# A change to a kernel

A Trainium2 kernel in raw Bass for eight cores. Each change is traced through the code before it is run; then its result is given, and at the end why.

## The inputs

From the reference program:

~~~python
D_MODEL = 1024
BATCH = 8
SEQ = 4096
DEPTH = 2
PLE_DIM = 256
N_MIXERS = 2
N_GLA_LAYERS = (DEPTH + 1) // 2
N_SWA_LAYERS = DEPTH // 2
GLA_HEADS = 4
GLA_DK = D_MODEL // 2 // GLA_HEADS
GLA_DV = D_MODEL // GLA_HEADS
GLA_LOWRANK = 16
GLA_TAU = 16.0
GLA_CHUNK = 64
GLA_IN_COLS = 2 * GLA_HEADS * GLA_DK + 2 * GLA_HEADS * GLA_DV + GLA_LOWRANK
SWA_HEAD_DIM = 64
SWA_Q_HEADS = D_MODEL // SWA_HEAD_DIM
SWA_KV_HEADS = 4
SWA_WINDOW = 128
SWA_BLOCK = 128
SWA_IN_COLS = (SWA_Q_HEADS + 2 * SWA_KV_HEADS) * SWA_HEAD_DIM
D_FF = 4 * D_MODEL
DEEPNORM_ALPHA = (2.0 * DEPTH) ** 0.25
DEEPNORM_BETA = (8.0 * DEPTH) ** -0.25
LN_EPS = 1e-5
RMS_EPS = 1e-5
kernel_name = 'hybrid_gla_swa_sink_deepnorm'
def setup_inputs(seed: int = 0) -> dict:
    key = jax.random.key(seed)
    ks = jax.random.split(key, 22)
    nrm = jax.random.normal
    f32 = jnp.float32
    D = D_MODEL
    x = nrm(ks[0], (BATCH, SEQ, D), f32)
    p = nrm(ks[1], (DEPTH, BATCH, SEQ, PLE_DIM), f32)
    gla_w_in = nrm(ks[2], (N_GLA_LAYERS, D, GLA_IN_COLS), f32) * D ** -0.5
    gla_w_gk_up = nrm(ks[3], (N_GLA_LAYERS, GLA_LOWRANK, GLA_HEADS * GLA_DK), f32) * GLA_LOWRANK ** -0.5
    gla_b_gk = 0.1 * nrm(ks[4], (N_GLA_LAYERS, GLA_HEADS * GLA_DK), f32)
    gla_norm_g = 1.0 + 0.02 * nrm(ks[5], (N_GLA_LAYERS, GLA_DV), f32)
    gla_w_out = nrm(ks[6], (N_GLA_LAYERS, GLA_HEADS * GLA_DV, D), f32) * (GLA_HEADS * GLA_DV) ** -0.5 * DEEPNORM_BETA
    swa_w_qkv = nrm(ks[7], (N_SWA_LAYERS, D, SWA_IN_COLS), f32) * D ** -0.5
    swa_b_qkv = 0.02 * nrm(ks[8], (N_SWA_LAYERS, SWA_IN_COLS), f32)
    swa_sinks = 0.5 * nrm(ks[9], (N_SWA_LAYERS, SWA_Q_HEADS), f32)
    swa_w_out = nrm(ks[10], (N_SWA_LAYERS, SWA_Q_HEADS * SWA_HEAD_DIM, D), f32) * (SWA_Q_HEADS * SWA_HEAD_DIM) ** -0.5 * DEEPNORM_BETA
    swa_b_out = 0.02 * nrm(ks[11], (N_SWA_LAYERS, D), f32)
    mlp_w_up = nrm(ks[12], (DEPTH, D, D_FF), f32) * D ** -0.5
    mlp_w_down = nrm(ks[13], (DEPTH, D_FF, D), f32) * D_FF ** -0.5 * DEEPNORM_BETA
    ln1_g = 1.0 + 0.02 * nrm(ks[14], (DEPTH, D), f32)
    ln1_b = 0.02 * nrm(ks[15], (DEPTH, D), f32)
    ln2_g = 1.0 + 0.02 * nrm(ks[16], (DEPTH, D), f32)
    ln2_b = 0.02 * nrm(ks[17], (DEPTH, D), f32)
    ple_w_proj = nrm(ks[18], (DEPTH, PLE_DIM, D), f32) * PLE_DIM ** -0.5
    ple_w_gate = nrm(ks[19], (DEPTH, D, D), f32) * D ** -0.5
    ple_b_gate = 0.02 * nrm(ks[20], (DEPTH, D), f32)
    return {'x': x, 'p': p,
            'gla_w_in': gla_w_in, 'gla_w_gk_up': gla_w_gk_up, 'gla_b_gk': gla_b_gk,
            'gla_norm_g': gla_norm_g, 'gla_w_out': gla_w_out,
            'swa_w_qkv': swa_w_qkv, 'swa_b_qkv': swa_b_qkv, 'swa_sinks': swa_sinks,
            'swa_w_out': swa_w_out, 'swa_b_out': swa_b_out,
            'mlp_w_up': mlp_w_up, 'mlp_w_down': mlp_w_down,
            'ln1_g': ln1_g, 'ln1_b': ln1_b, 'ln2_g': ln2_g, 'ln2_b': ln2_b,
            'ple_w_proj': ple_w_proj, 'ple_w_gate': ple_w_gate, 'ple_b_gate': ple_b_gate}
~~~

## The kernel

This version passes the check below. Parts that the changes do not touch are left out, as marked.

~~~python
from contextlib import ExitStack
import numpy as np
import concourse.bass as bass
import concourse.mybir as mybir
from concourse.bass_utils import run_bass_kernel_spmd
F32 = mybir.dt.float32
BF16 = mybir.dt.bfloat16
AF = mybir.ActivationFunctionType
ALU = mybir.AluOpType
D = 1024
SEQ = 4096
NB = 8
G = 512
NT = G // 128
NG = SEQ // G
NJ = 2 * NG
UW = 4096
ALPHA = float((2.0 * 2) ** 0.25)
LN_EPS = 1e-5
RMS_EPS = 1e-5
GLA_TAU = 16.0
HALF_LN = -0.6931471805599453
QSCALE = float(128 ** -0.5)
SLOTS = 7
def _fm(W):
    K, M = W.shape
    kc, mc = K // 128, M // 128
    return np.ascontiguousarray(W.reshape(kc, 128, mc, 128).transpose(1, 2, 0, 3)).reshape(128, mc * kc * 128)
def _tm(W, width):
    K, M = W.shape
    kc, nh = K // 128, M // width
    return np.ascontiguousarray(W.reshape(kc, 128, nh, width).transpose(1, 2, 0, 3)).reshape(128, nh * kc * width)
def _hperm():
    cols = []
    for c in range(2):
        for j in range(4):
            for hd in (8 * c + j, 8 * c + 4 + j):
                cols.extend(range(hd * 64, hd * 64 + 64))
    return np.array(cols)
# ... lines 40 to 43 left out
UNITS = (L0_UNITS, L1_UNITS)
NU = L0_N + L1_N
SM_BGK, SM_BQ, SM_BK, SM_SNK, SM_ROW, SM_LNC = 0, 4, 12, 14, 22, 278
SM_W = SM_LNC + 64
# ... lines 48 to 51 left out
    hp = _hperm()
# ... lines 53 to 64 left out
    wpj = np.stack([_tm(f(inp["ple_w_proj"][l]), 512) for l in range(2)])
# ... lines 66 to 86 left out
def prep_core(x, p):
    T = x.shape[0]
    ng = T // G
    xt = np.ascontiguousarray(x.reshape(ng, G, 8, 128).transpose(0, 3, 2, 1)).reshape(ng, 128, 8 * G)
    pt = np.ascontiguousarray(p.reshape(2, ng, G, 2, 128).transpose(0, 1, 4, 3, 2)).reshape(2, ng, 128, 2 * G)
    return dict(x=np.ascontiguousarray(x), xt=xt, pt=pt)
def layer_of(j):
    return j // NG
def group_of(j):
    return j % NG
def on_act(kind, *key):
    if kind == "up":
        return key[1] % 4 != 3
    if kind == "tr":
        return key[2] % 2 == 1
    if kind == "nrm":
        return key[2] % 2 == 0
    if kind in ("v", "hp"):
        return key[1] % 2 == 0
    return key[1] % 2 == 1
HALVED = ("up", "tr", "nrm", "v", "hp", "hc", "ot")
def mlp_steps(j):
    out = [[("up", j, m)] for m in range(32)]
    for half in range(2):
        for uu in range(4):
            for t in range(NT):
                out.append([("dn", j, half, uu, t)])
    for t in range(1, NT):
        out[-NT + t].append(("rst", j, 2, t - 1))
    out[-2].append(("nrm", j, 2, 0))
    out[-1].append(("nrm", j, 2, 1))
    return out
def post_steps(j):
    out = [(("rst", j, 2, 3), 0), (("nrm", j, 2, 2), 0), (("nrm", j, 2, 3), 0)]
    for q in range(4):
        out.append((("tr", j, 2, q), 0.5 if q else 3.0))
        out.append((("res", j, 2, q), 0))
    late = []
    for t in range(NT):
        for half in range(2):
            out.append((("gt", j, t, half), 0.7 if t + half else 1.2))
            out += late
            late = [(("gb", j, t, half), 0)]
            if half and layer_of(j) == 0:
                late.append((("hc", j, t), 0))
            if half and layer_of(j) == 0 and t:
                out.append((("hp", j, t - 1), 0.3))
    out += late
    if j + 1 < NJ:
        out.append((("lp", j + 1), 0))
    if layer_of(j) == 0:
        out.append((("hp", j, NT - 1), 1.0))
    return out
def tail_steps(j, last_half):
    out = last_half
    out += [(("res", j, 1, 0), 0), (("nrm", j, 1, 3), 0), (("res", j, 1, 1), 0)]
    out += [(("tr", j, 1, q), 0.5 if q else 2.0) for q in range(4)]
    out += [(("res", j, 1, 2), 0), (("res", j, 1, 3), 0)]
    return out
def wo_steps(j, t):
    out = [(("wo", j, t, 0), 0.7), (("wo", j, t, 1), 0.7)]
    if t:
        out.insert(1, (("nrm", j, 1, t - 1), 0))
    out.append((("rst", j, 1, t), 0))
    return out
def pre0_steps(j):
# ... lines 153 to 160 left out
    out.append((("lh", j), 0))
    late = []
    for half in range(2):
        for t in range(NT):
            out += [(("ra", j, t, half), 0.6)] + late
            late = [(("rb", j, t, half), 0)]
    out += [(("kt", j, 0), 0), (("ab", j, 0), 1.0)] + late + [(("kh", j, 0), 1.0)]
    for t in range(NT):
        out += [(("c1", j, t), 1.2), (("c2", j, t), 0)]
        if t + 1 < NT:
            out += [(("kt", j, t + 1), 0), (("ab", j, t + 1), 1.2), (("kh", j, t + 1), 1.2)]
        else:
            out += [(("none",), 1.5)]
        out.append((("og", j, t), 0))
        if t:
            out += wo_steps(j, t - 1)
        out.append((("ot", j, t), 1.0 if t else 2.0))
    last = wo_steps(j, NT - 1)
    last[0] = (last[0][0], 1.5)
    return tail_steps(j, out + last)
def pre1_steps(j):
    out = [(("lh", j), 0)]
    out += [(("q1", j, cc), 0.6) for cc in range(8)]
    out += [(("k1", j, m), 0.6) for m in range(2)]
    out += [(("v1", j, t), 0.5) for t in range(NT)]
    out += [(("bo", j, t), 0) for t in range(NT)]
    nu = 2 * NT
    for u in range(nu + 1):
        if u < nu:
            out.append((("sc", j, u, 0), 0.9))
        if u >= 2:
            out.append((("vc", j, u - 2), 0))
        if u:
            out += [(("va", j, u - 1), 1.2), (("vb", j, u - 1), 0)]
        if u < nu:
            out.append((("sc", j, u, 1), 0.9))
        if u >= 4 and u % 2 == 0:
            if u == nu:
                out.append((("vc", j, nu - 1), 0))
            out += wo_steps(j, u // 2 - 2)
    out.append((("kv", j), 0))
    last = wo_steps(j, NT - 1)
    return tail_steps(j, out + last)
def woven(main, side, ahead):
    total = sum(gap for _, gap in side)
    rate = (len(main) - ahead) / total if total else 0
    out, at, due = [], 0, 0.0
    for step, gap in side:
# ... lines 209 to 216 left out
def pre_steps(j):
    return pre0_steps(j) if layer_of(j) == 0 else pre1_steps(j)
def whole_order():
    out = [("lx", 0), ("lx", 1)] + [s for s, _ in pre0_steps(0)]
    at = out.index(("v", 0, 2, 1))
    out.insert(at, ("lp", 0))
    casts = 0
    for j in range(NJ):
        side = []
        if j:
            side.append((("lx", j + 1), 0))
            side += post_steps(j - 1)
        if j + 1 < NJ:
            side += pre_steps(j + 1)
        else:
            side = side[1:]
        main = mlp_steps(j)
        if 2 <= j < 7:
            for at in (4, 16, 28, 40, 52):
                if casts < L1_N:
                    main[at].append(("bg", casts))
                    casts += 1
        out += woven(main, side, 3)
    assert casts == L1_N
    return out + [s for s, _ in post_steps(NJ - 1)]
def unit_of(step):
    kind, j = step[0], step[1] if len(step) > 1 else None
# ... lines 244 to 251 left out
    if kind in ("q", "k"):
# ... lines 253 to 259 left out
    if kind in ("k1", "v1"):
        return j, "kv0"
    return None
def block_id(unit):
    j, name = unit
    return UNITS[layer_of(j)][name.rstrip("0123456789")] + int(name.lstrip("abcdefghijklmnopqrstuvwxyz")) + (L0_N if layer_of(j) else 0)
def ring_plan(order):
    first, last = {}, {}
    for i, step in enumerate(order):
# ... lines 269 to 282 left out
    def __init__(self):
        self.value = {}
    def __call__(self, name, n):
        if n <= self.value.get(name, 0):
            return False
        self.value[name] = n
        return True
PE_SEMS = ["up", "dn", "tr", "gt", "pj", "hp", "gkl", "da", "v", "q", "k", "ra", "ab", "kh", "c1", "c2", "ot", "wo", "q1", "k1", "v1", "sc", "va"]
DVE_SEMS = ["ini", "up", "dn", "bst", "mv", "nmr", "nrm", "tr", "gt", "pj", "gb", "hc", "hp", "gkl", "db", "v", "q", "k", "rb", "ab", "sb", "sf", "og", "ot",
            "wo", "q1", "v1", "sc", "vd", "vc", "car"]
ACT_SEMS = ["ini", "relu", "up", "lnv", "rst", "nrm", "tr", "res", "gt", "hc", "hp", "da1", "da", "dx", "db", "v", "ra", "kt", "kh", "ssq", "lns", "c1", "ot", "k1", "sc", "vl", "vb"]
POOL_SEMS = ["ini", "rm", "res", "dc", "rb", "bo", "sc", "kv"]
def build_nc():
    order = whole_order()
    place, behind, first = ring_plan(order)
    first_at = {}
    for u, i in first.items():
# ... lines 300 to 316 left out
    def stores_before(u):
        return stored[u]
    number, count = {}, {}
    for step in order:
        names = [step]
        if step[0] in HALVED:
# ... lines 323 to 326 left out
    def N(kind, *key):
        return number.get((kind,) + key, 0)
    def evicted(kind, *key):
        if on_act(kind, *key):
            return "act_" + kind, N(kind + "A", *key)
        return "dve_" + kind, N(kind + "D", *key)
    dn_number = {}
    for step in order:
        if step[0] == "dn" and step[3] == 3:
            dn_number[step[1], step[2], step[4]] = len(dn_number) + 1
    def dn_count(j, half, t):
        return dn_number[j, half, t]
    lnr_uses = []
    for step in order:
# ... lines 341 to 346 left out
    x_d = nc.dram_tensor("x", [SEQ, D], F32, kind="ExternalInput").ap()
    xt_d = nc.dram_tensor("xt", [NG, 128, 8 * G], F32, kind="ExternalInput").ap()
    pt_d = nc.dram_tensor("pt", [2, NG, 128, 2 * G], F32, kind="ExternalInput").ap()
    ws_d = nc.dram_tensor("ws", [NU, 128, UW], F32, kind="ExternalInput").ap()
    wpj_d = nc.dram_tensor("wpj", [2, 128, 2048], F32, kind="ExternalInput").ap()
    lnr_d = nc.dram_tensor("lnr", [4, 128, 2 * D], F32, kind="ExternalInput").ap()
    bor_d = nc.dram_tensor("bor", [128, D], F32, kind="ExternalInput").ap()
    wgl_d = nc.dram_tensor("wgl", [128, 128], F32, kind="ExternalInput").ap()
    wgu_d = nc.dram_tensor("wgu", [16, 512], F32, kind="ExternalInput").ap()
    sm_d = nc.dram_tensor("small", [128, SM_W + 256], F32, kind="ExternalInput").ap()
    bgr_d = nc.dram_tensor("bgr", [128, 2 * D], F32, kind="ExternalInput").ap()
    y_d = nc.dram_tensor("y", [SEQ, D], F32, kind="ExternalOutput").ap()
    wsb_d = nc.dram_tensor("wsb", [NU, 128, UW], BF16).ap()
    h1_d = nc.dram_tensor("hmid", [SEQ, D], F32).ap()
    xt1_d = nc.dram_tensor("xtmid", [NG, 128, 8 * G], BF16).ap()
    bos_d = nc.dram_tensor("bos", [128, D], F32).ap()
    st = ExitStack()
    with st:
        def sb(name, shape, dt):
            return st.enter_context(nc.sbuf_tensor(name, shape, dt))
        h_tok = [sb(f"h{c}", [128, NT, D], F32) for c in range(2)]
        xT = [sb(f"xT{c}", [128, 8, G], BF16) for c in range(2)]
        NAR = 32
# ... lines 370 to 376 left out
        S_f = carry[:, 0:2048].bitcast(F32).rearrange("p (h e) -> p h e", h=4)
        S_b = carry[:, 2048:3072].rearrange("p (h e) -> p h e", h=4)
        kT = carry[:, 0:1280].rearrange("p (m t) -> p m t", m=2)
        v_sb = carry[:, 1280:3200].rearrange("p (t e) -> p t e", t=NT + 1)
        pT = sb("pT", [128, 2, G], BF16)
        wpj = sb("wpj_sb", [128, 2048], BF16)
# ... lines 383 to 391 left out
        mv = [sb(f"mv{c}", [128, NT, 2], F32) for c in range(2)]
        bst = [sb(f"bst{c}", [128, NT, 12], F32) for c in range(2)]
        lnv = [sb(f"lnv{c}", [128, NT], F32) for c in range(2)]
        rstd = [sb(f"rstd{c}", [128, NT], F32) for c in range(2)]
        nmr = [sb(f"nmr{c}", [128, NT], F32) for c in range(2)]
        ebl = sb("ebl", [128, 4, NT], F32)
        ssq = sb("ssq", [128, 4], F32)
        lns = sb("lns", [128, 4], F32)
        rinv = sb("rinv", [128, 4], F32)
        ps = [st.enter_context(nc.psum_tensor(f"ps{i}", [128, 512], F32)) for i in range(8)]
        psb = [p_[:].bitcast(BF16) for p_ in ps]
        S = {}
        for e, kinds in (("pe", PE_SEMS), ("dve", DVE_SEMS), ("act", ACT_SEMS), ("pool", POOL_SEMS)):
            for k in kinds:
                S[f"{e}_{k}"] = st.enter_context(nc.semaphore(f"{e}_{k}"))
# ... lines 407 to 409 left out
        for n in dma_names:
            S[n] = st.enter_context(nc.semaphore(n))
        A_Q, A_K, A_V, A_G, A_X, A_KH, A_KHT, A_A, A_OG, A_S, A_P = 0, 4, 8, 16, 24, 24, 26, 28, 30, 16, 8
        def blk(c, i, n=1):
            return ar[c][:, i * 512:(i + n) * 512]
        def xin(c, kc):
            return blk(c, A_X + kc)
        def gate(c, t):
            return blk(c, A_G + 2 * t, 2)
        def p_blk(c, u, kt, hl):
            return blk(c, A_P + (u % 4) * 4 + kt * 2 + hl)
        def heads(ap):
            return ap.rearrange("p (j i) -> p j i", j=4)
        def slot_of(step):
            return ring[place[unit_of(step)]]
        def load_of(step):
            return landed[unit_of(step)]
        def chain(j):
            return j % 2
        def ln_col(j, w):
            return SM_LNC + layer_of(j) * 32 + (w - 1) * 16
        def half_of(i):
            return slice(i * 512, (i + 1) * 512)
        def tile_of(t):
            return slice(t * 128, (t + 1) * 128)
        side = {}
        turn = 0
        for step in order:
            k = step[0]
            if k in ("tr", "hp", "gkl", "da", "v", "q", "k", "ra", "q1", "k1", "v1"):
                side[step] = 4 + turn % 4
                turn += 1
            elif k == "gt":
                turn += turn % 2
                side[step] = 4 + turn % 4
                turn += 2
            elif k in ("ab", "ot"):
                side[step] = 6
            elif k == "kh":
                side[step] = 7
            elif k in ("c1", "sc"):
                side[step] = 4
# ... lines 452 to 455 left out
        def bank_of(step):
            if step[0] == "up":
                return step[2] % 4
            if step[0] == "dn":
                return step[4]
            return side[step]
        def input_ready(j):
            return ("lx" if layer_of(j) == 0 else "lm") + str(chain(j)), 16 * (group_of(j) // 2 + 1)
        def hid_ready(j, m):
            return (("act_up", N("upA", j, m)), ("dve_up", N("upD", j, m)))
        def rows_ready(j, t):
            return f"lh{chain(j)}{t}", 16 * (j // 2 + 1)
        def normed(j, w):
            return N("trA", j, w, 3), N("trD", j, w, 2)
        last_gt = lambda j: N("gt", j, NT - 1, 1)
        with nc.Block() as block:
            @block.tensor
            def _(pe):
                due = Reached()
                empty = {b: ("dve_ini", 0) for b in range(8)}
                for step in order:
# ... lines 477 to 529 left out
                    elif kind == "gt":
# ... lines 531 to 538 left out
                        if due("dve_tr", d):
                            pe.wait_ge(S["dve_tr"], d)
                        for kc in range(8):
                            ins = pe.matmul(ps[b][:], lhsT=xT[c][:, kc, tile_of(t)], rhs=wt[:, half_of(kc)], start=(kc == 0), stop=(kc == 7))
                        ins.then_inc(S["pe_gt"], 1)
                        empty[b] = ("dve_gt", N(*step))
                        name, n = empty[b + 1]
                        if due(name, n):
                            pe.wait_ge(S[name], n)
                        if due("wpj", 16 * (layer_of(j) + 1)):
                            pe.wait_ge(S["wpj"], 16 * (layer_of(j) + 1))
                        if due("pT", 16 * N("lp", j)):
                            pe.wait_ge(S["pT"], 16 * N("lp", j))
                        for k2 in range(2):
                            ins = pe.matmul(ps[b + 1][:], lhsT=pT[:, k2, tile_of(t)], rhs=wpj[:, half_of(half * 2 + k2)], start=(k2 == 0), stop=(k2 == 1))
                        ins.then_inc(S["pe_pj"], 1)
                        empty[b + 1] = ("dve_pj", N("gb", j, t, half))
                    elif kind == "hp":
                        _, j, t = step
                        b = bank_of(step)
                        name, n = empty[b]
                        if due(name, n):
                            pe.wait_ge(S[name], n)
# ... lines 562 to 637 left out
                    elif kind == "kh":
# ... lines 639 to 645 left out
                        if due("act_kt", N("kt", j, t)):
                            pe.wait_ge(S["act_kt"], N("kt", j, t))
                        for hd in range(4):
                            ins = pe.transpose(psb[b][:, tile_of(hd)], blk(c, A_KHT + t % 2)[:, tile_of(hd)], identb[:])
                        ins.then_inc(S["pe_kh"], 1)
                        empty[b] = ("act_kh", N(*step))
                    elif kind == "c1":
                        _, j, t = step
                        c, b0 = chain(j), bank_of(step)
                        if due("dve_ab", N("ab", j, t)):
                            pe.wait_ge(S["dve_ab"], N("ab", j, t))
                        name, n = evicted("v", j, t, 1)
                        if due(name, n):
                            pe.wait_ge(S[name], n)
                        if due("dve_ini", 2):
                            pe.wait_ge(S["dve_ini"], 2)
                        if due("dve_sb", N(*step) - 1):
                            pe.wait_ge(S["dve_sb"], N(*step) - 1)
                        for half in range(2):
                            b = b0 + half
                            name, n = empty[b]
                            if due(name, n):
                                pe.wait_ge(S[name], n)
                            for q_ in range(2):
# ... lines 670 to 675 left out
                    elif kind == "c2":
                        _, j, t = step
                        c, b0 = chain(j), bank_of(step)
                        if due("act_kh", N("kh", j, t)):
                            pe.wait_ge(S["act_kh"], N("kh", j, t))
                        for half in range(2):
                            b = b0 + half
# ... lines 683 to 794 left out
            def _(dve):
# ... lines 796 to 803 left out
                dve.tensor_scalar(out=nbgk[:], in0=small[:, SM_BGK:SM_BGK + 4], scalar1=-1.0, scalar2=None, op0=ALU.mult).then_inc(S["dve_ini"], 1)
                xnb_free = {t: ("pe_tr", 0) for t in range(NT)}
                halves = 0
                for step in order:
# ... lines 808 to 832 left out
                    elif kind == "nrm":
# ... lines 834 to 838 left out
                        if not on_act(*step):
                            name, n = xnb_free[t]
                            if due(name, n):
                                dve.wait_ge(S[name], n)
                            dve.tensor_scalar(out=xnb[:, t, :], in0=h_tok[c][:, t, :], scalar1=mv[c][:, t, 0:1], scalar2=rstd[c][:, t:t + 1], op0=ALU.subtract, op1=ALU.mult).then_inc(S["dve_nrm"], 1)
                        xnb_free[t] = ("pe_tr", N("tr", j, w, 3))
                    elif kind == "tr" and not on_act(*step):
# ... lines 846 to 855 left out
                    elif kind == "gt":
# ... lines 857 to 859 left out
                        if due("bgb", 16 * (layer_of(j) + 1)):
                            dve.wait_ge(S["bgb"], 16 * (layer_of(j) + 1))
                        if due("pe_gt", N(*step)):
                            dve.wait_ge(S["pe_gt"], N(*step))
                        if t >= 2 and due("dve_gb", N("gb", j, t - 2, half)):
                            dve.wait_ge(S["dve_gb"], N("gb", j, t - 2, half))
                        dve.tensor_tensor(out=sg[:], in0=ps[b][:], in1=bgb[:, half_of(half)], op=ALU.add).then_inc(S["dve_gt"], 1)
                    elif kind == "gb":
                        _, j, t, half = step
                        c, b = chain(j), bank_of(("gt", j, t, half)) + 1
                        sg = fbuf[(t * 2 + half) % 4]
                        hs = h_tok[c][:, t, half_of(half)]
                        if due("act_gt", N("gt", j, t, half)):
                            dve.wait_ge(S["act_gt"], N("gt", j, t, half))
                        if due("pe_pj", N("gt", j, t, half)):
                            dve.wait_ge(S["pe_pj"], N("gt", j, t, half))
                        dve.scalar_tensor_tensor(out=sg[:], in0=sg[:], scalar=1.0, in1=ps[b][:], op0=ALU.add, op1=ALU.mult).then_inc(S["dve_pj"], 1)
                        if due("pool_res", N("res", j, 2, t)):
                            dve.wait_ge(S["pool_res"], N("res", j, 2, t))
                        if due("dve_pj", N(*step)):
                            dve.wait_ge(S["dve_pj"], N(*step))
                        dve.scalar_tensor_tensor(out=hs, in0=sg[:], scalar=0.5, in1=hs, op0=ALU.mult, op1=ALU.add).then_inc(S["dve_gb"], 1)
                    elif kind == "hc":
                        _, j, t = step
                        if not on_act(*step):
                            if due("dve_gb", N("gb", j, t, 1)):
                                dve.wait_ge(S["dve_gb"], N("gb", j, t, 1))
                            name, n = xnb_free[t]
                            if due(name, n):
# ... lines 889 to 891 left out
                    elif kind == "hp" and not on_act(*step):
                        _, j, t = step
                        b = bank_of(step)
                        if due("pe_hp", N(*step)):
                            dve.wait_ge(S["pe_hp"], N(*step))
                        dve.tensor_copy(out=xT[chain(j)][:, :, tile_of(t)], in_=psb[b].rearrange("p (k i) -> p k i", k=8)).then_inc(S["dve_hp"], 1)
                    elif kind == "gkl":
                        _, j = step
# ... lines 900 to 902 left out
                    elif kind == "db":
                        _, j, hd = step
                        X, E = fbuf[(hd % 2) * 2], fbuf[(hd % 2) * 2 + 1]
# ... lines 906 to 915 left out
                    elif kind == "q":
# ... lines 917 to 919 left out
                        if due("pe_q", N(*step)):
                            dve.wait_ge(S["pe_q"], N(*step))
                        dve.scalar_tensor_tensor(out=blk(chain(j), A_Q + hd), in0=ps[bank_of(step)][:], scalar=QSCALE, in1=fbuf[(hd % 2) * 2 + 1][:], op0=ALU.mult, op1=ALU.mult).then_inc(S["dve_q"], 1)
                    elif kind == "k":
                        _, j, hd = step
                        if due("pe_k", N(*step)):
                            dve.wait_ge(S["pe_k"], N(*step))
                        dve.tensor_tensor(out=blk(chain(j), A_K + hd), in0=ps[bank_of(step)][:], in1=fbuf[(hd % 2) * 2][:], op=ALU.mult).then_inc(S["dve_k"], 1)
                    elif kind == "rb":
                        _, j, t, half = step
                        sg = fbuf[(half * NT + t) % 4]
                        if due("act_ra", N("ra", j, t, half)):
                            dve.wait_ge(S["act_ra"], N("ra", j, t, half))
                        dve.scalar_tensor_tensor(out=sg[:], in0=sg[:], scalar=1.0, in1=ps[bank_of(("ra", j, t, half))][:], op0=ALU.add, op1=ALU.mult).then_inc(S["dve_rb"], 1)
                    elif kind == "ab":
                        _, j, t = step
                        if due("pool_ini", 2):
                            dve.wait_ge(S["pool_ini"], 2)
                        if due("pe_ab", N(*step)):
                            dve.wait_ge(S["pe_ab"], N(*step))
                        dve.tensor_tensor(out=heads(blk(chain(j), A_A + t % 2)), in0=heads(ps[bank_of(step)][:]), in1=mask2[:, 1:2, :].broadcast_to([128, 4, 128]), op=ALU.mult).then_inc(S["dve_ab"], 1)
                    elif kind == "c2":
                        _, j, t = step
# ... lines 943 to 945 left out
                        if due("pool_dc", N("dc", j, 3)):
                            dve.wait_ge(S["pool_dc"], N("dc", j, 3))
                        if due("dve_ini", 2):
                            dve.wait_ge(S["dve_ini"], 2)
                        if due("dve_sf", 2 * N(*step) - 2):
                            dve.wait_ge(S["dve_sf"], 2 * N(*step) - 2)
                        for hd in range(4):
                            ins = dve.scalar_tensor_tensor(out=S_b[:, hd, :], in0=S_f[:, hd, :], scalar=ebl[:, hd, t:t + 1], in1=ps[b0 + hd // 2][:, (hd % 2) * 256:(hd % 2) * 256 + 256], op0=ALU.mult, op1=ALU.add)
                        ins.then_inc(S["dve_sb"], 1)
                        if due("dve_sb", N(*step)):
                            dve.wait_ge(S["dve_sb"], N(*step))
                        for hd in range(4):
                            ins = dve.scalar_tensor_tensor(out=S_f[:, hd, :], in0=S_f[:, hd, :], scalar=ebl[:, hd, t:t + 1], in1=ps[b0 + hd // 2][:, (hd % 2) * 256:(hd % 2) * 256 + 256], op0=ALU.mult, op1=ALU.add)
                            if hd % 2 == 1:
                                ins.then_inc(S["dve_sf"], 1)
                    elif kind == "og":
                        _, j, t = step
                        c = chain(j)
                        b0 = bank_of(("c1", j, t))
                        if due("act_c1", N("c1", j, t)):
                            dve.wait_ge(S["act_c1"], N("c1", j, t))
                        if due("pool_rb", N("rb", j, t, 1)):
                            dve.wait_ge(S["pool_rb"], N("rb", j, t, 1))
                        if due("pe_ot", N("ot", j, t) - 1):
                            dve.wait_ge(S["pe_ot"], N("ot", j, t) - 1)
                        for hd in range(4):
                            cs = slice((hd % 2) * 256, (hd % 2) * 256 + 256)
# ... lines 973 to 975 left out
                    elif kind == "ot" and not on_act(*step):
# ... lines 977 to 980 left out
                        if due("pe_ot", N(*step)):
                            dve.wait_ge(S["pe_ot"], N(*step))
                        dve.tensor_copy(out=xT[c][:, :, tile_of(t)], in_=psb[bank_of(step)].rearrange("p (k i) -> p k i", k=8)).then_inc(S["dve_ot"], 1)
                    elif kind == "wo":
                        _, j, t, half = step
# ... lines 986 to 992 left out
                        if due("pool_bo", N("bo", j, t)):
                            dve.wait_ge(S["pool_bo"], N("bo", j, t))
                        dve.scalar_tensor_tensor(out=hs, in0=hs, scalar=ALPHA, in1=ps[b][:], op0=ALU.mult, op1=ALU.add).then_inc(S["dve_wo"], 1)
                        if due("dve_wo", N(*step)):
                            dve.wait_ge(S["dve_wo"], N(*step))
                        dve.bn_stats(out=bst[c][:, t, half * 6:(half + 1) * 6], in_=hs).then_inc(S["dve_bst"], 1)
                        halves += 1
                        if half == 1:
                            if due("dve_bst", halves):
                                dve.wait_ge(S["dve_bst"], halves)
                            dve.bn_aggr(out=mv[c][:, t, :], in_=bst[c][:, t, :]).then_inc(S["dve_mv"], 1)
                    elif kind == "q1":
                        _, j, cc = step
                        if due("pe_q1", N(*step)):
                            dve.wait_ge(S["pe_q1"], N(*step))
                        dve.tensor_scalar(out=blk(chain(j), cc), in0=ps[bank_of(step)][:], scalar1=small[:, SM_BQ + cc:SM_BQ + cc + 1], scalar2=0.125, op0=ALU.add, op1=ALU.mult).then_inc(S["dve_q1"], 1)
                    elif kind == "k1" and step == ("k1", NG, 0):
                        if due("dve_sf", 2 * N("c2", NG - 1, NT - 1)):
                            dve.wait_ge(S["dve_sf"], 2 * N("c2", NG - 1, NT - 1))
                        if due("pe_c2", N("c2", NG - 1, NT - 1)):
                            dve.wait_ge(S["pe_c2"], N("c2", NG - 1, NT - 1))
                        dve.memset(v_sb, 1.0).then_inc(S["dve_car"], 1)
                        dve.wait_ge(S["dve_car"], 1)
                        for i in (0, 2, 3, 5):
                            dve.memset(v_sb[:, 0, i * 64:(i + 1) * 64], 0.0)
                        dve.memset(kT[:, :, 0:128], 0.0).then_inc(S["dve_car"], 1)
                    elif kind == "v1":
# ... lines 1020 to 1028 left out
                        dve.tensor_tensor(out=v_sb[:, t + 1, :].rearrange("p (c a e) -> p c a e", c=2, a=3)[:, :, 0:3:2, :], in0=ps[bank_of(step)][:, 0:256].rearrange("p (c a e) -> p c a e", c=2, a=2),
                                          in1=small[:, SM_ROW:SM_ROW + 256].rearrange("p (c a e) -> p c a e", c=2, a=2), op=ALU.add).then_inc(S["dve_v1"], 1)
                    elif kind == "sc":
                        _, j, u, kt = step
# ... lines 1033 to 1035 left out
                        if due("act_sc", 2 * N(*step) - 1):
                            dve.wait_ge(S["act_sc"], 2 * N(*step) - 1)
                        dve.tensor_tensor(out=heads(pb), in0=heads(pb), in1=mask2[:, kt:kt + 1, :].broadcast_to([128, 4, 128]), op=ALU.mult).then_inc(S["dve_sc"], 1)
                    elif kind == "va":
                        _, j, u = step
# ... lines 1041 to 1059 left out
            def _(act):
# ... lines 1061 to 1066 left out
                for step in order:
# ... lines 1068 to 1152 left out
                    elif kind == "da":
                        _, j, hd = step
                        X = fbuf[(hd % 2) * 2]
# ... lines 1156 to 1171 left out
                    elif kind == "dc":
                        _, j, hd = step
                        X, E = fbuf[(hd % 2) * 2], fbuf[(hd % 2) * 2 + 1]
# ... lines 1175 to 1198 left out
                    elif kind == "kt":
# ... lines 1200 to 1207 left out
                        if due("pe_kh", N("kh", j, t) - 2):
                            act.wait_ge(S["pe_kh"], N("kh", j, t) - 2)
                        for hd in range(4):
                            ins = act.activation(out=blk(c, A_KHT + t % 2)[:, tile_of(hd)], in_=blk(c, A_K + hd)[:, tile_of(t)], func=AF.Copy, scale=ebl[:, hd, t:t + 1])
                        ins.then_inc(S["act_kt"], 1)
                    elif kind == "kh":
                        _, j, t = step
                        if due("pe_c2", N("c2", j, t) - 2):
                            act.wait_ge(S["pe_c2"], N("c2", j, t) - 2)
                        if due("pe_kh", N(*step)):
                            act.wait_ge(S["pe_kh"], N(*step))
                        act.copy(out=blk(chain(j), A_KH + t % 2), in_=psb[bank_of(step)][:, 0:512]).then_inc(S["act_kh"], 1)
                    elif kind == "c1":
                        _, j, t = step
# ... lines 1222 to 1224 left out
                        if due("dve_og", N("og", j, t) - 1):
                            act.wait_ge(S["dve_og"], N("og", j, t) - 1)
                        if due("pool_rb", N("rb", j, NT - 1, 1)):
                            act.wait_ge(S["pool_rb"], N("rb", j, NT - 1, 1))
                        for hd in range(4):
                            ins = act.activation(out=fbuf[hd][:, 0:256], in_=ps[b0 + hd // 2][:, (hd % 2) * 256:(hd % 2) * 256 + 256], func=AF.Square, accum_out=ssq[:, hd:hd + 1])
                        ins.then_inc(S["act_ssq"], 1)
                        if due("act_ssq", N(*step)):
                            act.wait_ge(S["act_ssq"], N(*step))
                        act.activation(out=lns[:], in_=ssq[:], func=AF.Ln, bias=RMS_EPS, scale=1.0 / 256.0).then_inc(S["act_lns"], 1)
                        if due("act_lns", N(*step)):
                            act.wait_ge(S["act_lns"], N(*step))
                        act.activation(out=rinv[:], in_=lns[:], func=AF.Exp, scale=-0.5, bias=HALF_LN).then_inc(S["act_c1"], 1)
                    elif kind == "ot" and on_act(*step):
                        _, j, t = step
                        c = chain(j)
                        if due("sx" + str(c), 16 * (j // 2)):
                            act.wait_ge(S["sx" + str(c)], 16 * (j // 2))
                        if due("pe_ot", N(*step)):
                            act.wait_ge(S["pe_ot"], N(*step))
                        act.copy(out=xT[c][:, :, tile_of(t)], in_=psb[bank_of(step)].rearrange("p (k i) -> p k i", k=8)).then_inc(S["act_ot"], 1)
                    elif kind == "k1":
                        _, j, m = step
# ... lines 1248 to 1254 left out
                    elif kind == "sc":
                        _, j, u, kt = step
                        c, b0 = chain(j), bank_of(step)
                        if u >= 4:
                            if due("pe_va", N("va", j, u - 4)):
                                act.wait_ge(S["pe_va"], N("va", j, u - 4))
                        if due("pe_sc", N(*step)):
                            act.wait_ge(S["pe_sc"], N(*step))
                        for hl in range(2):
                            act.activation(out=p_blk(c, u, kt, hl), in_=ps[b0 + hl][:], func=AF.Exp).then_inc(S["act_sc"], 1)
                    elif kind == "vb":
                        _, j, u = step
# ... lines 1267 to 1274 left out
            def _(pool):
                due = Reached()
                def cast_blocks(units):
                    for u in units:
                        slot = place[u]
                        if u in fresh:
                            pool.dma_start(out=ring[slot][:], in_=ws_d[block_id(u)]).then_inc(S[f"cast{slot}"], 16)
                def rows_next(turn):
                    if turn < len(lnr_uses):
                        if lnr_uses[turn][0] == "bo":
                            pool.dma_start(out=lnr[:, 0, :], in_=bos_d[:, :]).then_inc(S["lnr"], 16)
                        else:
                            _, j, w = lnr_uses[turn]
                            pool.dma_start(out=lnr[:].rearrange("p a d -> p (a d)"), in_=lnr_d[layer_of(j) * 2 + w - 1]).then_inc(S["lnr"], 16)
# ... lines 1289 to 1300 left out
                for i, step in enumerate(order):
                    kind = step[0]
                    if kind == "lx" and 2 <= step[1] < NG:
                        _, j = step
                        c = chain(j)
                        if due("pe_dn", N("dn", j - 2, 1, 3, NT - 1)):
                            pool.wait_ge(S["pe_dn"], N("dn", j - 2, 1, 3, NT - 1))
                        pool.dma_start(out=blk(c, A_X, 8), in_=xt_d[group_of(j)]).then_inc(S[f"lx{c}"], 16)
                    elif kind == "bg":
# ... lines 1310 to 1317 left out
                                pool.wait_ge(S[f"bg{k % 4}"], 16 * (k // 4))
                        pool.dma_start(out=wsb_d[L0_N + k], in_=ws_d[L0_N + k]).then_inc(S[f"bg{k % 4}"], 16)
                    elif kind == "lp":
                        _, j = step
                        layer = layer_of(j)
                        if j:
                            if due("pe_pj", N("gt", j - 1, NT - 1, 1)):
                                pool.wait_ge(S["pe_pj"], N("gt", j - 1, NT - 1, 1))
                            if due("dve_gt", N("gt", j - 1, NT - 1, 1)):
                                pool.wait_ge(S["dve_gt"], N("gt", j - 1, NT - 1, 1))
                        pool.dma_start(out=pT[:].rearrange("p k t -> p (k t)"), in_=pt_d[layer, group_of(j)]).then_inc(S["pT"], 16)
                        if j in (0, NG):
                            pool.dma_start(out=wpj[:], in_=wpj_d[layer]).then_inc(S["wpj"], 16)
                            pool.dma_start(out=bgb[:], in_=bgr_d[:, layer * D:(layer + 1) * D]).then_inc(S["bgb"], 16)
                    elif kind == "dc":
                        _, j, hd = step
                        if due("act_db", N(*step)):
                            pool.wait_ge(S["act_db"], N(*step))
                        pool.tensor_copy(out=ebl[:, hd, :], in_=fbuf[(hd % 2) * 2 + 1][:].rearrange("p (t i) -> p t i", t=NT)[:, :, 127]).then_inc(S["pool_dc"], 1)
                    elif kind == "rb":
                        _, j, t, half = step
# ... lines 1339 to 1343 left out
                        pool.tensor_tensor(out=blk(chain(j), A_G + 2 * t + half).rearrange("p (a e) -> p a e", a=2), in0=sg[:].rearrange("p (a e) -> p a e", a=2),
                                           in1=small[:, SM_ROW:SM_ROW + 256].unsqueeze(1).broadcast_to([128, 2, 256]), op=ALU.mult).then_inc(S["pool_rb"], 1)
                    elif kind == "res":
                        _, j, w, t = step
                        c, turn = chain(j), lnr_turn[("res", j, w)]
                        if due("lnr", 16 * (turn + 1)):
                            pool.wait_ge(S["lnr"], 16 * (turn + 1))
                        if due("act_res", N(*step)):
                            pool.wait_ge(S["act_res"], N(*step))
                        pool.tensor_tensor(out=h_tok[c][:, t, :], in0=h_tok[c][:, t, :], in1=lnr[:, 0, :], op=ALU.mult).then_inc(S["pool_rm"], 1)
                        if due("pool_rm", N(*step)):
                            pool.wait_ge(S["pool_rm"], N(*step))
# ... lines 1356 to 1469 left out
def kernel(**inputs):
    shared = prep_shared(inputs)
    x = np.asarray(inputs["x"], np.float32)
    p = np.asarray(inputs["p"], np.float32)
    nc = build_nc()
    in_maps = []
    for c in range(NB):
        m = dict(shared)
        m.update(prep_core(x[c], p[:, c]))
        in_maps.append(m)
    res = run_bass_kernel_spmd(nc, in_maps, core_ids=list(range(NB)))
    return np.stack([r["y"] for r in res.results], axis=0).astype(np.float32)
~~~

## The check

Each version is built for the chip and then run in the instruction-level simulator with its race detector on. The run must end, and the outputs must be finite and agree with the reference within bounds. A version can fail by a data race, a semaphore race, a deadlock, NaN or inf, wrong values, a read of memory that it has not written, or a refusal by the build. The simulator fills memory that was never written with NaN and refuses most reads of bytes that still belong to an earlier tile.

## Change 1, to the kernel above

~~~diff
--- before.py
+++ after.py
@@ -119,28 +119,27 @@
 def post_steps(j):
     out = [(("rst", j, 2, 3), 0), (("nrm", j, 2, 2), 0), (("nrm", j, 2, 3), 0)]
     for q in range(4):
-        out.append((("tr", j, 2, q), 0.5 if q else 3.0))
+        out.append((("tr", j, 2, q), 0.5 if q else 4.0))
         out.append((("res", j, 2, q), 0))
-    late = []
-    for t in range(NT):
-        for half in range(2):
-            out.append((("gt", j, t, half), 0.7 if t + half else 1.2))
-            out += late
-            late = [(("gb", j, t, half), 0)]
-            if half and layer_of(j) == 0:
-                late.append((("hc", j, t), 0))
-            if half and layer_of(j) == 0 and t:
-                out.append((("hp", j, t - 1), 0.3))
-    out += late
+    hand = layer_of(j) == 0
+    for i in range(2 * NT):
+        out.append((("gt", j, i // 2, i % 2), 0.8 if i else 2.0))
+        if i:
+            out.append((("gb", j, (i - 1) // 2, (i - 1) % 2), 0))
+        if hand and i and i % 2 == 0:
+            out.append((("hc", j, i // 2 - 1), 0))
+        if hand and i > 3 and i % 2 == 0:
+            out.append((("hp", j, i // 2 - 2), 0.2))
+    out.append((("gb", j, NT - 1, 1), 1.0))
     if j + 1 < NJ:
         out.append((("lp", j + 1), 0))
-    if layer_of(j) == 0:
-        out.append((("hp", j, NT - 1), 1.0))
+    if hand:
+        out += [(("hc", j, NT - 1), 0), (("hp", j, NT - 2), 0.3), (("hp", j, NT - 1), 2.0)]
     return out
 def tail_steps(j, last_half):
     out = last_half
     out += [(("res", j, 1, 0), 0), (("nrm", j, 1, 3), 0), (("res", j, 1, 1), 0)]
-    out += [(("tr", j, 1, q), 0.5 if q else 2.0) for q in range(4)]
+    out += [(("tr", j, 1, q), 0.5 if q else 3.0) for q in range(4)]
     out += [(("res", j, 1, 2), 0), (("res", j, 1, 3), 0)]
     return out
 def wo_steps(j, t):
@@ -164,36 +163,36 @@
         for t in range(NT):
             out += [(("ra", j, t, half), 0.6)] + late
             late = [(("rb", j, t, half), 0)]
-    out += [(("kt", j, 0), 0), (("ab", j, 0), 1.0)] + late + [(("kh", j, 0), 1.0)]
+    out += [(("kt", j, 0), 0), (("ab", j, 0), 0.6)] + late + [(("kh", j, 0), 0.8), (("kt", j, 1), 0), (("ab", j, 1), 0.6), (("kh", j, 1), 0.8)]
     for t in range(NT):
-        out += [(("c1", j, t), 1.2), (("c2", j, t), 0)]
-        if t + 1 < NT:
-            out += [(("kt", j, t + 1), 0), (("ab", j, t + 1), 1.2), (("kh", j, t + 1), 1.2)]
+        out += [(("c1", j, t), 1.0), (("c2", j, t), 0), (("sb", j, t), 0)]
+        if t:
+            proj = wo_steps(j, t - 1)
+            out += [(proj[0][0], 1.0)] + proj[1:-2] + [(("og", j, t), 0), (proj[-2][0], 0.3), proj[-1]]
         else:
-            out += [(("none",), 1.5)]
-        out.append((("og", j, t), 0))
-        if t:
-            out += wo_steps(j, t - 1)
-        out.append((("ot", j, t), 1.0 if t else 2.0))
+            out += [(("og", j, t), 0)]
+        if t + 2 < NT:
+            out += [(("kt", j, t + 2), 0), (("ab", j, t + 2), 1.0), (("kh", j, t + 2), 0.4)]
+        out.append((("ot", j, t), 1.2 if t else 2.2))
     last = wo_steps(j, NT - 1)
     last[0] = (last[0][0], 1.5)
     return tail_steps(j, out + last)
 def pre1_steps(j):
     out = [(("lh", j), 0)]
-    out += [(("q1", j, cc), 0.6) for cc in range(8)]
-    out += [(("k1", j, m), 0.6) for m in range(2)]
-    out += [(("v1", j, t), 0.5) for t in range(NT)]
+    out += [(("q1", j, cc), 1.0) for cc in range(8)]
+    out += [(("k1", j, m), 1.0) for m in range(2)]
+    out += [(("v1", j, t), 0.8) for t in range(NT)]
     out += [(("bo", j, t), 0) for t in range(NT)]
     nu = 2 * NT
     for u in range(nu + 1):
         if u < nu:
-            out.append((("sc", j, u, 0), 0.9))
+            out.append((("sc", j, u, 0), 1.0))
         if u >= 2:
             out.append((("vc", j, u - 2), 0))
         if u:
-            out += [(("va", j, u - 1), 1.2), (("vb", j, u - 1), 0)]
+            out += [(("va", j, u - 1), 1.0), (("vb", j, u - 1), 0)]
         if u < nu:
-            out.append((("sc", j, u, 1), 0.9))
+            out.append((("sc", j, u, 1), 1.0))
         if u >= 4 and u % 2 == 0:
             if u == nu:
                 out.append((("vc", j, nu - 1), 0))
@@ -288,9 +287,9 @@
         self.value[name] = n
         return True
 PE_SEMS = ["up", "dn", "tr", "gt", "pj", "hp", "gkl", "da", "v", "q", "k", "ra", "ab", "kh", "c1", "c2", "ot", "wo", "q1", "k1", "v1", "sc", "va"]
-DVE_SEMS = ["ini", "up", "dn", "bst", "mv", "nmr", "nrm", "tr", "gt", "pj", "gb", "hc", "hp", "gkl", "db", "v", "q", "k", "rb", "ab", "sb", "sf", "og", "ot",
+DVE_SEMS = ["ini", "up", "dn", "bst", "mv", "nmr", "nrm", "tr", "gt", "pj", "gb", "hc", "hp", "gkl", "db", "v", "q", "k", "rb", "ab", "sf", "og", "ot",
             "wo", "q1", "v1", "sc", "vd", "vc", "car"]
-ACT_SEMS = ["ini", "relu", "up", "lnv", "rst", "nrm", "tr", "res", "gt", "hc", "hp", "da1", "da", "dx", "db", "v", "ra", "kt", "kh", "ssq", "lns", "c1", "ot", "k1", "sc", "vl", "vb"]
+ACT_SEMS = ["ini", "relu", "up", "lnv", "rst", "nrm", "tr", "res", "gt", "hc", "hp", "da1", "da", "dx", "db", "v", "ra", "kt", "kh", "ssq", "lns", "c1", "sb", "ot", "k1", "sc", "vl", "vb"]
 POOL_SEMS = ["ini", "rm", "res", "dc", "rb", "bo", "sc", "kv"]
 def build_nc():
     order = whole_order()
@@ -436,13 +435,9 @@
         turn = 0
         for step in order:
             k = step[0]
-            if k in ("tr", "hp", "gkl", "da", "v", "q", "k", "ra", "q1", "k1", "v1"):
+            if k in ("tr", "hp", "gt", "gb", "gkl", "da", "v", "q", "k", "ra", "q1", "k1", "v1"):
                 side[step] = 4 + turn % 4
                 turn += 1
-            elif k == "gt":
-                turn += turn % 2
-                side[step] = 4 + turn % 4
-                turn += 2
             elif k in ("ab", "ot"):
                 side[step] = 6
             elif k == "kh":
@@ -542,7 +537,10 @@
                             ins = pe.matmul(ps[b][:], lhsT=xT[c][:, kc, tile_of(t)], rhs=wt[:, half_of(kc)], start=(kc == 0), stop=(kc == 7))
                         ins.then_inc(S["pe_gt"], 1)
                         empty[b] = ("dve_gt", N(*step))
-                        name, n = empty[b + 1]
+                    elif kind == "gb":
+                        _, j, t, half = step
+                        b = bank_of(step)
+                        name, n = empty[b]
                         if due(name, n):
                             pe.wait_ge(S[name], n)
                         if due("wpj", 16 * (layer_of(j) + 1)):
@@ -550,9 +548,9 @@
                         if due("pT", 16 * N("lp", j)):
                             pe.wait_ge(S["pT"], 16 * N("lp", j))
                         for k2 in range(2):
-                            ins = pe.matmul(ps[b + 1][:], lhsT=pT[:, k2, tile_of(t)], rhs=wpj[:, half_of(half * 2 + k2)], start=(k2 == 0), stop=(k2 == 1))
+                            ins = pe.matmul(ps[b][:], lhsT=pT[:, k2, tile_of(t)], rhs=wpj[:, half_of(half * 2 + k2)], start=(k2 == 0), stop=(k2 == 1))
                         ins.then_inc(S["pe_pj"], 1)
-                        empty[b + 1] = ("dve_pj", N("gb", j, t, half))
+                        empty[b] = ("dve_pj", N(*step))
                     elif kind == "hp":
                         _, j, t = step
                         b = bank_of(step)
@@ -659,8 +657,8 @@
                             pe.wait_ge(S[name], n)
                         if due("dve_ini", 2):
                             pe.wait_ge(S["dve_ini"], 2)
-                        if due("dve_sb", N(*step) - 1):
-                            pe.wait_ge(S["dve_sb"], N(*step) - 1)
+                        if due("act_sb", N(*step) - 1):
+                            pe.wait_ge(S["act_sb"], N(*step) - 1)
                         for half in range(2):
                             b = b0 + half
                             name, n = empty[b]
@@ -866,13 +864,13 @@
                         dve.tensor_tensor(out=sg[:], in0=ps[b][:], in1=bgb[:, half_of(half)], op=ALU.add).then_inc(S["dve_gt"], 1)
                     elif kind == "gb":
                         _, j, t, half = step
-                        c, b = chain(j), bank_of(("gt", j, t, half)) + 1
+                        c, b = chain(j), bank_of(step)
                         sg = fbuf[(t * 2 + half) % 4]
                         hs = h_tok[c][:, t, half_of(half)]
                         if due("act_gt", N("gt", j, t, half)):
                             dve.wait_ge(S["act_gt"], N("gt", j, t, half))
-                        if due("pe_pj", N("gt", j, t, half)):
-                            dve.wait_ge(S["pe_pj"], N("gt", j, t, half))
+                        if due("pe_pj", N(*step)):
+                            dve.wait_ge(S["pe_pj"], N(*step))
                         dve.scalar_tensor_tensor(out=sg[:], in0=sg[:], scalar=1.0, in1=ps[b][:], op0=ALU.add, op1=ALU.mult).then_inc(S["dve_pj"], 1)
                         if due("pool_res", N("res", j, 2, t)):
                             dve.wait_ge(S["pool_res"], N("res", j, 2, t))
@@ -949,11 +947,8 @@
                             dve.wait_ge(S["dve_ini"], 2)
                         if due("dve_sf", 2 * N(*step) - 2):
                             dve.wait_ge(S["dve_sf"], 2 * N(*step) - 2)
-                        for hd in range(4):
-                            ins = dve.scalar_tensor_tensor(out=S_b[:, hd, :], in0=S_f[:, hd, :], scalar=ebl[:, hd, t:t + 1], in1=ps[b0 + hd // 2][:, (hd % 2) * 256:(hd % 2) * 256 + 256], op0=ALU.mult, op1=ALU.add)
-                        ins.then_inc(S["dve_sb"], 1)
-                        if due("dve_sb", N(*step)):
-                            dve.wait_ge(S["dve_sb"], N(*step))
+                        if due("act_sb", N(*step) - 1):
+                            dve.wait_ge(S["act_sb"], N(*step) - 1)
                         for hd in range(4):
                             ins = dve.scalar_tensor_tensor(out=S_f[:, hd, :], in0=S_f[:, hd, :], scalar=ebl[:, hd, t:t + 1], in1=ps[b0 + hd // 2][:, (hd % 2) * 256:(hd % 2) * 256 + 256], op0=ALU.mult, op1=ALU.add)
                             if hd % 2 == 1:
@@ -1007,8 +1002,8 @@
                             dve.wait_ge(S["pe_q1"], N(*step))
                         dve.tensor_scalar(out=blk(chain(j), cc), in0=ps[bank_of(step)][:], scalar1=small[:, SM_BQ + cc:SM_BQ + cc + 1], scalar2=0.125, op0=ALU.add, op1=ALU.mult).then_inc(S["dve_q1"], 1)
                     elif kind == "k1" and step == ("k1", NG, 0):
-                        if due("dve_sf", 2 * N("c2", NG - 1, NT - 1)):
-                            dve.wait_ge(S["dve_sf"], 2 * N("c2", NG - 1, NT - 1))
+                        if due("act_sb", N("sb", NG - 1, NT - 1)):
+                            dve.wait_ge(S["act_sb"], N("sb", NG - 1, NT - 1))
                         if due("pe_c2", N("c2", NG - 1, NT - 1)):
                             dve.wait_ge(S["pe_c2"], N("c2", NG - 1, NT - 1))
                         dve.memset(v_sb, 1.0).then_inc(S["dve_car"], 1)
@@ -1235,6 +1230,12 @@
                         if due("act_lns", N(*step)):
                             act.wait_ge(S["act_lns"], N(*step))
                         act.activation(out=rinv[:], in_=lns[:], func=AF.Exp, scale=-0.5, bias=HALF_LN).then_inc(S["act_c1"], 1)
+                    elif kind == "sb":
+                        if due("dve_ini", 2):
+                            act.wait_ge(S["dve_ini"], 2)
+                        if due("dve_sf", 2 * N(*step)):
+                            act.wait_ge(S["dve_sf"], 2 * N(*step))
+                        act.copy(out=S_b, in_=S_f).then_inc(S["act_sb"], 1)
                     elif kind == "ot" and on_act(*step):
                         _, j, t = step
                         c = chain(j)
@@ -1321,8 +1322,8 @@
                         _, j = step
                         layer = layer_of(j)
                         if j:
-                            if due("pe_pj", N("gt", j - 1, NT - 1, 1)):
-                                pool.wait_ge(S["pe_pj"], N("gt", j - 1, NT - 1, 1))
+                            if due("pe_pj", N("gb", j - 1, NT - 1, 1)):
+                                pool.wait_ge(S["pe_pj"], N("gb", j - 1, NT - 1, 1))
                             if due("dve_gt", N("gt", j - 1, NT - 1, 1)):
                                 pool.wait_ge(S["dve_gt"], N("gt", j - 1, NT - 1, 1))
                         pool.dma_start(out=pT[:].rearrange("p k t -> p (k t)"), in_=pt_d[layer, group_of(j)]).then_inc(S["pT"], 16)
~~~

### Trace

1. Diff in order.
 - `post_steps`: `gt` i, then `gb` i-1, then `hc`, `hp`; the last `gb`, `lp`, `hc` 3, `hp` 2, `hp` 3 close it.
 - `tail_steps`: one gap number.
 - `pre0_steps`: `kt`/`ab`/`kh` run two tiles ahead; `sb` is added; `og` sits between the two `wo` halves; `none` goes.
 - `pre1_steps`: gaps only.
 - Semaphores: `dve_sb` goes, `act_sb` comes.
 - `side`: `gt` and `gb` each take one rotating bank of 4..7.
 - PE: `gb` is a step of its own; `c1` waits on `act_sb`.
 - DVE: `gb` bank; `c2` writes only `S_f`; `k1` waits on `act_sb`.
 - ACT: `sb` copies `S_f` to `S_b`.
 - Pool: `lp` uses `gb` numbers.

2. The order of `post_steps`, by hand for layer 0: gt0; gt1, gb0; gt2, gb1, hc0; gt3, gb2; gt4, gb3, hc1, hp0; gt5, gb4; gt6, gb5, hc2, hp1; gt7, gb6; gb7, lp, hc3, hp2, hp3. Each of the 8 `gt`, 8 `gb`, 4 `hc` and 4 `hp` appears once. `hc` t needs `gb` (t,1), index 2t+1: hc0 follows gb1, hc3 follows gb7. Each `hp` t follows its `hc` t.

3. Can `hp` overwrite `xT` columns that a `gt` still reads? The eviction writes `tile_of(t)` after `pe_hp`. hp0 comes after gt4 on PE, hp1 after gt6, and hp2 and hp3 after gt7. The Trainium skill says matmuls start and complete in program order, so `pe_hp` implies that the readers (indices 2t, 2t+1) are done.

4. Banks. With a first bank r: gt0 r, gt1 r+1, gb0 r+2, gt2 r+3, gb1 r, gt3 r+1, gb2 r+2, gt4 r+3, gb3 r, hp0 r+1, all modulo 4 over 4..7. gb1 reuses gt0's bank and waits `empty[b] = ("dve_gt", N(*step))`, set by gt0. A later user of gb1's bank waits `("dve_pj", N(*step))`. The DVE read uses `bank_of(step)`, the same bank. `dve_pj` rises once per `gb`, in the same order, so the count matches. Old code needed an even bank for `b + 1`; no printed line uses that pair now.

5. Could `gt`/`gb` wait in a circle? DVE at gb0 waits `act_gt` 1 and `pe_pj` 1; PE issues gb0 after gt1, whose bank is released by earlier steps. DVE at gt4 (t=2) waits `dve_gb` of index 0, earlier in the list. At gt7 it waits for gb3, also earlier. Every printed wait points back in the single order. `fbuf` index 0..3 is reused only at i+4 behind `dve_gb`, so the two outstanding gates do not collide.

6. `pT`, `wpj`, `bgb`. The PE waits on `wpj` and `pT` moved with the matmul into `gb`. `lp` j+1 stands after gb7 and waits `pe_pj` N(gb, j, 3, 1) plus `dve_gt`, so reloading at j = NG follows the last reader. Values of N for `gt` and `gb` are equal, 8 per group.

7. The two-ahead tiles. Order: kt0 ab0 kh0 kt1 ab1 kh1; then c1 0, c2 0, sb 0, og 0, kt2 ab2 kh2, ot 0; c1 1, c2 1, sb 1, wo(0,0), og 1, wo(0,1), rst 0, kt3 ab3 kh3, ot 1; at t=2 and 3 no further triples. Slots `t % 2`: ab2 writes `A_A` slot 0, last read by c1 0; DVE waits `pe_ab`, issued on PE after c1 0. ab3 stands the same way to c1 1. `kt` 2 waits `pe_kh` N-2, kh0. `kh` 2 waits `pe_c2` N-2, c2 0, before ab2 on PE. Two slots suffice.

8. Blocks 24..31 are also `A_X`. Does the earlier kt1/ab1/kh1 overwrite input still read by `ra`? ab1 and kh1 evictions follow PE steps issued after every `ra`. kt1's writer is ACT, whose waits before the write are left out (1200-1207); it comes after kt0 and kh0 on ACT, and kh0 waited for `pe_kh`, issued after all `ra`. That wait closes it.

9. `wo_steps` slicing. For t-1 = 0 the list is wo0, wo1, rst: `proj[1:-2]` is empty, `proj[-2]` is wo1, `proj[-1]` rst. For t-1 = 1 or 2 it is wo0, nrm, wo1, rst: the middle is nrm. Nothing is lost; `last` handles tile 3.

10. Question: is wo(t-1,0) before og t a deadlock? `c1` t holds banks 4 and 5 until og t. If `wo` half 0 used bank 4 or 5, PE would wait for og t while DVE waits in wo(t-1,0) ahead of it. The banks of `c2`, `va` and `wo` are in lines 452 to 455, left out; the printed lines do not put `wo` there. In any other bank (6 or 7) the previous users are c2 t (released by `dve_sf`, DVE c2 t earlier in the list) or an earlier `wo`, `ab`, `kh`, `ot`, all earlier. This stays the open risk.

11. The state, `S_f` and `S_b`. DVE c2 N waits `dve_sf` 2N-2, then `act_sb` N-1, so `S_f` is not overwritten while ACT copies it. ACT sb N waits `dve_sf` 2N: both increments (hd 1, hd 3) done. Those four DVE ops retire in FIFO order and the increments ride on ops 1 and 3. PE c1 N+1 waits `act_sb` N. N=1: c1 waits 0 and `dve_ini` 2, so the initial state is used; last of a group, N=4, feeds c1 of the next group as N=5. `c2` and `sb` are both numbered once per tile.

12. WAR on `S_b`: does ACT overwrite what c1 N reads? c1 N precedes c2 N on PE; DVE c2 N accumulates c2's PSUM result, its PE wait lying in lines 943-945 left out and untouched; `dve_sf` then reaches ACT. Removed waits: `dve_sb` N separated the two DVE loops that read and wrote `S_f`; with the first loop gone nothing remains for it to separate.

13. Circle through ACT: c1 N on ACT waits og N-1; sb N waits c2 N on DVE, which waits sb N-1 and kh N via PE, all earlier. `og` N comes after. Closed.

14. `act.copy(out=S_b, in_=S_f)`: fp32 to bf16, SBUF to SBUF, both [128, 4, 256], in disjoint columns of `carry` (0..2047, 2048..3071). ScalarE may do this, and ACTIVATE converts through fp32.

15. `k1` at NG: `memset` of `v_sb` (columns 1280..3199) and `kT` overlaps both states. `act_sb` of the last `sb` implies the last `dve_sf` and the end of ACT's read and write; `pe_c2` implies the last c1 read. Both are waited for, so the swap of semaphores loses nothing.

16. Other names: `unit_of`, `ring_plan` and `woven` are partly left out; they work from the order, and `gb` already existed as a step. One semaphore replaces another, so the count is unchanged.

17. Weighing: no printed line gives a race or a stale value. The riskiest new access is ACT reading `S_f` between two DVE updates, closed by `dve.wait_ge(S["act_sb"], N(*step) - 1)` and ACT's `dve_sf` 2N wait. What remains is the unseen bank of `wo`, which would show as a hang. The forecast is a pass.

Verdict before the run: it passes the check (chance of passing: 82 in 100).

### Result

The version deadlocked.

~~~text
DeadlockException: Deadlock detected!
simulate(): machine quiescent with 5 timeline(s) still parked — deadlock:
  Core 0: DVE waits for PE, PE waits for DVE.
  Core 0: DVE is stuck at I-19105 (EventSemaphore, just before kernel.py:938): pe_ab (Sem112) is 8 and must be >= 9. PE I-2338 (Matmult, kernel.py:633) would add 1, but comes 4 instructions after I-2334, where PE is stuck; 23 more instructions would add to it.
  Core 0: PE is stuck at I-2334 (EventSemaphore, just before kernel.py:633): dve_rb (Sem141) is 23 and must be >= 24. DVE I-19108 (TensorScalarPtr, kernel.py:931) would add 1, but comes 3 instructions after I-19105, where DVE is stuck; 40 more instructions would add to it.
  Core 0: SP is stuck at I-30827 (EventSemaphore, just before kernel.py:1466): pe_dn (Sem101) is 34 and must be >= 36. PE I-2347 (Matmult, kernel.py:507) would add 1, but comes 13 instructions after I-2334, where PE is stuck; 477 more instructions would add to it.
  Core 0: PL is stuck at I-29507 (EventSemaphore, just before kernel.py:1345): dve_rb (Sem141) is 23 and must be >= 24. DVE I-19108 (TensorScalarPtr, kernel.py:931) would add 1, but comes 3 instructions after I-19105, where DVE is stuck; 40 more instructions would add to it.
  Core 0: ACT is stuck at I-24391 (EventSemaphore, just before kernel.py:1214): pe_kh (Sem113) is 8 and must be >= 9. PE I-2352 (Matmult, kernel.py:647) would add 1, but comes 18 instructions after I-2334, where PE is stuck; 23 more instructions would add to it.
~~~

## Trying a fix

DVE waits at ab for pe_ab 9, tile 0 of group 2. PE cannot issue that matmul: it waits for dve_rb 24, the last rb of group 2. In pre0_steps this rb sits in late, behind ab on DVE. ab always uses bank 6, so the last ra likely held it. The new side rotation gives each gt and gb one bank. A layer-0 group then likely takes 57 turns, so the last ra moves through banks 4, 5, 6 in groups 0, 1, 2 (lines 153-160 are left out). The old gt alignment likely kept it at 4 or 5. The repair should release any rotating bank before fixed bank 6 is requested. Moving late before ab does so for every rotation; retuning turn would not. Other printed rotating steps evict at their own step.

~~~diff
--- before.py
+++ after.py
@@ -164,5 +164,5 @@
             out += [(("ra", j, t, half), 0.6)] + late
             late = [(("rb", j, t, half), 0)]
-    out += [(("kt", j, 0), 0), (("ab", j, 0), 0.6)] + late + [(("kh", j, 0), 0.8), (("kt", j, 1), 0), (("ab", j, 1), 0.6), (("kh", j, 1), 0.8)]
+    out += [(("kt", j, 0), 0)] + late + [(("ab", j, 0), 0.6), (("kh", j, 0), 0.8), (("kt", j, 1), 0), (("ab", j, 1), 0.6), (("kh", j, 1), 0.8)]
     for t in range(NT):
         out += [(("c1", j, t), 1.0), (("c2", j, t), 0), (("sb", j, t), 0)]
~~~

The last rb now precedes ab on DVE and needs only the last ra from PE and ACT, so bank 6 is freed before DVE reaches ab. Counts, gaps and PE order stay the same. The wo order already ran through groups 0 and 1, which eases that risk. A race in the handover of S_f or S_b, or a fault in layer 1, could still have been hidden. A pass is likely. Chance of passing: 84 in 100.

The patched version passed the check.

The pass bears out the cause and, with every later group run, the order of `wo` too; it was not run on a chip. The patch cures the fault: on DVE the last `rb` precedes `ab` in any bank. It gives up only DVE's freedom to do `ab` first. The 57 turns rest on left-out lines, as the try says, and so does "Other printed rotating steps evict at their own step" in part: several evictions are not printed.

## Why change 1 failed

The engines walk one list. Waits on steps earlier in it cannot close a circle; a wait on a later one can. Here DVE evicts both the last `ra` and `ab`, whose bank is fixed by `side[step] = 6`. The `ab` step must therefore come after the eviction of that `ra` wherever it may hold bank 6.

The kernel before the change had the same order: `kt`, `ab`, `late`, `kh`. Only the turns protected it. Its `turn += turn % 2`, which the change removed, stretched the part of group 0's post after its 4 `tr` from 20 turns to 22, so group 2's last `ra` fell on turn 120, bank 4, instead of 118; later groups also gave bank 4. On a chip the two waits are equally unsatisfiable, a hang cause the Trainium skill lists (not run).

The trace in hindsight. Step 5's "Every printed wait points back in the single order" gave no cover here. It was tested on `gt` and `gb` only, and the wait that closed the circle, PE's before the `ab` matmul, stands in lines left out (562 to 637).

Step 4 closed with "no printed line uses that pair now", looking at the rounding only as a need of `gt`. The same `turn` places every later `ra`; counting turns through group 2 from the printed step keys gives 118 and bank 6.

Step 7 wrote the order as "kt0 ab0 kh0", dropping the `late` that the diff line shows between `ab` and `kh`, and checked only SBUF slots, not who empties bank 6.

Step 10 asked about this very kind of circle but only for `wo`. That order stands unchanged in the patched version, which passes, so the open risk did not deadlock there. Step 17's "What remains is the unseen bank of `wo`" is false: the circle between `ab` and the last `rb` remained too, and the forecast fell with it.

To carry over. When a change alters how a shared counter hands out PSUM banks, recount the banks of every later user over several groups, and check that each fixed-bank step comes after the eviction of whichever rotating step may hold that bank.
